# A change to a kernel

A Trainium2 kernel in Tile for eight cores. Each change is traced through the code before it is run; then its result is given, and at the end why.

## The inputs

From the reference program:

~~~python
D_MODEL = 2048
BATCH = 1
SEQ = 256
DEPTH = 1
DA_HEADS = 8
DA_HEAD_DIM = 64
DA_V_DIM = 2 * DA_HEAD_DIM
NSA_HEADS = 16
NSA_KV_GROUPS = 4
NSA_HEADS_PER_GROUP = NSA_HEADS // NSA_KV_GROUPS
NSA_HEAD_DIM = 64
CMP_BLOCK = 32
CMP_STRIDE = 16
CMP_HIDDEN = 256
SLC_BLOCK = 64
SLC_TOPK = 16
N_LOCAL_BLOCKS = 2
WINDOW = 512
Q_BLOCK = 128
REL_BUCKETS = 32
REL_MAX_DIST = 128
REL_HEADS = DA_HEADS + NSA_HEADS
PEER_HEADS = 8
PEER_NKEYS = 128
PEER_EXPERTS = PEER_NKEYS * PEER_NKEYS
PEER_KEY_DIM = 128
PEER_TOPK = 16
PEER_CHUNK = 128
DN_ALPHA = (2 * DEPTH) ** 0.25
DN_BETA = (8 * DEPTH) ** -0.25
LN_EPS = 1e-5
NEG = -1e30
FORCE_SCORE = 1e4
DA_QK_W = DA_HEADS * 2 * DA_HEAD_DIM
DA_V_W = DA_HEADS * DA_V_DIM
NSA_Q_W = NSA_HEADS * NSA_HEAD_DIM
NSA_KV_W = NSA_KV_GROUPS * NSA_HEAD_DIM
NSA_GATE_W = 3 * NSA_HEADS
IN_SIZES = (DA_QK_W, DA_QK_W, DA_V_W, NSA_Q_W, NSA_KV_W, NSA_KV_W, NSA_KV_W, NSA_KV_W, NSA_KV_W, NSA_KV_W, NSA_GATE_W, D_MODEL, D_MODEL)
~~~

The reference program's inputs, by name, type and shape, before any split over the cores:

~~~text
x: bfloat16 [1, 256, 2048]
w_in: bfloat16 [1, 2048, 9776]
da_lam_q: bfloat16 [1, 2, 64]
da_lam_k: bfloat16 [1, 2, 64]
da_subln_g: bfloat16 [1, 128]
cmp_pe_k: bfloat16 [1, 32, 64]
cmp_w1_k: bfloat16 [1, 2048, 256]
cmp_w2_k: bfloat16 [1, 256, 64]
cmp_pe_v: bfloat16 [1, 32, 64]
cmp_w1_v: bfloat16 [1, 2048, 256]
cmp_w2_v: bfloat16 [1, 256, 64]
w_branch_da: bfloat16 [1, 1024, 2048]
w_branch_nsa: bfloat16 [1, 1024, 2048]
w_out: bfloat16 [1, 2048, 2048]
ln1_g: bfloat16 [1, 2048]
ln1_b: bfloat16 [1, 2048]
peer_wq: bfloat16 [1, 2048, 1024]
peer_subkey1: bfloat16 [1, 128, 64]
peer_subkey2: bfloat16 [1, 128, 64]
peer_u: bfloat16 [1, 16384, 2048]
peer_v: bfloat16 [1, 16384, 2048]
ln2_g: bfloat16 [1, 2048]
ln2_b: bfloat16 [1, 2048]
rel_bias: bfloat16 [32, 24]
~~~

## The kernel

This version passes the check below. Parts that the changes do not touch are left out, as marked.

~~~python
import numpy as np
import concourse.bass as bass
from concourse import mybir
BF = mybir.dt.bfloat16
F32 = mybir.dt.float32
U32 = mybir.dt.uint32
AF = mybir.ActivationFunctionType
ALU = mybir.AluOpType
AX = mybir.AxisListType
GROUPS = [list(range(8))]
AXES = ("core_a", "core_b", "hbm")
ALPHA = 2.0 ** 0.25
NEG = -1e30
EPS = 1e-5
GC = 2.0 * 0.7978845608028654
# ... lines 16 to 41 left out
    for qt in range(2):
# ... lines 43 to 59 left out
def kernel(tc, ins, outs):
    nc = tc.nc
    V, S, P, T, Q = nc.vector, nc.scalar, nc.gpsimd, nc.tensor, nc.sync
# ... lines 63 to 68 left out
    with tc.sbuf_pool(name="keep", bufs=1) as kp, tc.sbuf_pool(name="ring", bufs=1) as rg:
# ... lines 70 to 74 left out
        def big(shape):
            return rg.tile(shape, BF, name="big", bufs=5)
        cst = kp.tile([128, 768], BF, name="cst")
        ident = cst[:, 0:128]
# ... lines 79 to 85 left out
        xT = big([128, 16, 256])
        oT = kp.tile([128, 2, 256], BF, name="oT")
        sg = kp.tile([128, 4, 256], BF, name="sg")
# ... lines 89 to 96 left out
        one = kp.tile([128, 1], F32, name="one")
# ... lines 98 to 102 left out
            def tile(self, shape, dt, name):
                return pq.tile(shape, dt, name=name, bufs=self.NB[name])
        pp = PS()
        front = tc.sbuf_pool(name="front", bufs=1)
        fp = front.__enter__()
        S.preload_act_table_set("natural_log_exp_and_others")
        ET = mybir.EngineType
        xn = [slot([128, 2048]) for _ in range(2)]
        lqk = fp.tile([128, 2, 2, 64], BF, name="lqk")
        subg = fp.tile([128, 1], BF, name="subg")
        pen = fp.tile([32, 2, 64], BF, name="pen")
        with tc.manual_schedule(engines={ET.Pool, ET.SP}):
# ... lines 115 to 123 left out
            bps = pp.tile([3, 384], F32, name="acc")
# ... lines 125 to 131 left out
        def wl(parts, dep=False):
            t = slot([128, 16, 128])
            o = 0
            for c0, n in parts:
                ld = Q.dma_start(out=t[:, :, o:o + n], in_=col(w_in, c0, n))
                if dep:
                    tc.add_manual_dep(ld.ins, vw.ins.name, mybir.DependencyInfo(
                        mybir.DependencyClass.Sync, mybir.DependencyReason.DATA), reason="bias first")
# ... lines 140 to 143 left out
        wkv = wl([(kvoff(0), 64), (kvoff(1), 64)])
        wqd = wl([(pid * 128, 128)], dep=True)
        wkd = wl([(pid * 128 + 1024, 128)])
        wv = big([128, 16, 256])
        Q.dma_start(out=wv[:, :, 0:128], in_=col(w_in, pid * 128 + 2048, 128))
        w1 = []
        for l8 in range(4):
# ... lines 151 to 154 left out
            w1.append(t)
        wqn = wl([(pid * 128 + 3072, 128)])
        wkk = wl([(kvoff(2), 64), (kvoff(4), 64)])
        wgs = fp.tile([128, 16, 6], BF, name="wgs")
        Q.dma_start(out=wgs[:], in_=col(w_in, pid * 6 + 5632, 6))
        Q.dma_start(out=wv[:, :, 128:192], in_=col(w_in, kvoff(3), 64))
        Q.dma_start(out=wv[:, :, 192:256], in_=col(w_in, kvoff(5), 64))
        wmg = [[], []]
        wb = []
        for b in range(2):
            for hk in range(2):
                t = slot([128, 8, 256])
                Q.dma_start(out=t[:], in_=w_in[hk * 1024:hk * 1024 + 1024, bass.ds(pid * 256 + (5680 + 2048 * b), 256)]
                            .rearrange("(k p) c -> p k c", p=128))
                wmg[b].append(t)
        for nm in ("w_branch_da", "w_branch_nsa"):
            t = kp.tile([128, 8, 256], BF, name=nm + "_s")
            Q.dma_start(out=t[:], in_=ins[nm][0].rearrange("(k p) c -> p k c", p=128))
            wb.append(t)
        uns = []
        def uload(n):
            for _ in range(n):
# ... lines 177 to 179 left out
                uns.append(un)
        uload(2)
        wo = kp.tile([128, 16, 256], BF, name="wo")
        for hk in range(2):
            Q.dma_start(out=wo[:, hk * 8:hk * 8 + 8, :],
                        in_=ins["w_out"][0][hk * 1024:hk * 1024 + 1024, :].rearrange("(k p) c -> p k c", p=128))
        uload(6)
        wq = kp.tile([128, 16, 128], BF, name="wq")
        Q.dma_start(out=wq[:], in_=ins["peer_wq"][0].rearrange("(k p) c -> p k c", p=128))
        subgf = fp.tile([128, 1], F32, name="subgf")
        P.tensor_copy(out=subgf[:], in_=subg[:])
        w2k = fp.tile([128, 2, 64], BF, name="w2k")
# ... lines 192 to 203 stand in the diff
                    S.copy(xT[:, g * 8:g * 8 + 8, tt * 128:(tt + 1) * 128], tp[:])
        def projT(lhs):
            ps = pp.tile([128, 256], F32, name="acc")
# ... lines 207 to 230 stand in the diff
            return d
        def softmax(ls, nm):
            mxn = fp.tile([128, 2], F32, name="mx" + nm)
            pr = fp.tile([128, 2, 256], BF, name="pr" + nm)
            sm = fp.tile([128, 2], F32, name="sm" + nm)
            for m in range(2):
                nk = ls[m].shape[-1]
# ... lines 238 to 244 stand in the diff
            T.matmul(lm[:, 0:nk], lhsT=q[64 * m:64 * m + 64, qs], rhs=k[64 * m:64 * m + 64, 0:nk],
# ... lines 246 to 264 stand in the diff
            d1 = diag(w2_[:], f"d1{qt}")
            wt_ps = pp.tile([128, 2, 128], F32, name="wtp")
            for kb in range(nkb):
                T.matmul(wt_ps[:, kb, :], lhsT=pr[:, 0, kb * 128:kb * 128 + 128], rhs=d0[:], start=True, stop=False)
# ... lines 269 to 274 stand in the diff
            junk = fp.tile([128, 128], BF, name="junk")
            ssq = fp.tile([128, 1], F32, name=f"ssq{qt}")
            S.activation(out=junk[:], in_=o_ps[:], func=AF.Square, accum_out=ssq[:])
            S.activation(out=ssq[:], in_=ssq[:], func=AF.Ln, scale=1.0 / 128.0, bias=epst[:])
# ... lines 279 to 287 stand in the diff
                inc = cc.remote_dma_broadcast_einops(dst, src, remote_sem=sem, repeat=repeat)
                cc.wait_inc(sem, inc, acquire=[dst])
        def alltoall(dst, src, rearrange, **kw):
            with tc.collective(replica_groups=GROUPS, shared_outs=[dst], sems=1) as cc:
# ... lines 292 to 434 stand in the diff
        lno = kp.tile([128, 2, 2], BF, name="lno")
        P.dma_start(out=lno[:, 0, :], in_=ins["ln1_g"][0][bass.ds(pid * 256, 256)].rearrange("(k p) -> p k", p=128))
        P.dma_start(out=lno[:, 1, :], in_=ins["ln1_b"][0][bass.ds(pid * 256, 256)].rearrange("(k p) -> p k", p=128))
# ... lines 438 to 458 stand in the diff
        uTs = []
        def ut(n, both=True):
            for _ in range(n):
                e, g = len(uTs) // 2, len(uTs) % 2
                if g == 0:
                    uT = rg.tile([128, 16, 128], BF, name="uT", bufs=NU)
                else:
                    uT = uTs[-1]
                tp = pp.tile([128, 8, 128], BF, name="ut")
                for k in range(8):
                    T.transpose(tp[:, k, :], uns[e][:, (g * 8 + k) * 128:(g * 8 + k + 1) * 128], ident)
                if both and g == 0:
                    V.tensor_copy(uT[:, 0:8, :], tp[:])
                else:
                    S.copy(uT[:, g * 8:g * 8 + 8, :], tp[:])
                uTs.append(uT)
        mx = mp.tile([128, 2, 256], BF, name="mx")
        mall = big([128, 8, 2, 256])
        bps2 = [pp.tile([128, 2, 256], F32, name="acc") for _ in range(2)]
        def branch(jt, b):
            for c in range(8):
                T.matmul(bps2[jt][:, b, :], lhsT=wb[b][:, c, jt * 128:jt * 128 + 128], rhs=oall[:, b, c, :],
# ... lines 481 to 483 left out
        t0 = mp.tile([128, 2, 256], F32, name="t0")
        for jt in range(2):
            V.tensor_tensor(out=t0[:, jt, :], in0=bps2[jt][:, 0, :], in1=sg[:, jt, :], op=ALU.mult)
        ut(2)
        for jt in range(2):
            branch(jt, 1)
            t1 = mp.tile([128, 256], F32, name="t1")
            V.tensor_tensor(out=t1[:], in0=bps2[jt][:, 1, :], in1=sg[:, 2 + jt, :], op=ALU.mult)
            V.tensor_tensor(out=mx[:, jt, :], in0=t0[:, jt, :], in1=t1[:], op=ALU.add)
        allgather(mall[:], mx[:], "R p b f -> S p R b f")
        lnof = kp.tile([128, 2, 2], F32, name="lnof")
        V.tensor_copy(lnof[:], lno[:])
        xo = f2()
        V.tensor_scalar(out=xo[:], in0=xT[:, bass.ds(pv * 2, 2), :], scalar1=ALPHA, scalar2=None, op0=ALU.mult)
        ut(6)
        zz = mp.tile([128, 2, 2, 256], BF, name="zz")
        zf = f2()
        zps = [pp.tile([128, 256], F32, name="acc") for _ in range(2)]
        sps = pp.tile([1, 512], F32, name="tp")
        for kb in range(2):
            for jt in range(2):
                for k in range(8):
                    T.matmul(zps[jt][:], lhsT=wo[:, 2 * k + kb, jt * 128:jt * 128 + 128], rhs=mall[:, k, kb, :],
                             start=(kb == 0 and k == 0), stop=(kb == 1 and k == 7))
        for jt in range(2):
            V.tensor_tensor(out=zf[:, jt, :], in0=xo[:, jt, :], in1=zps[jt][:], op=ALU.add)
            S.activation(out=zz[:, jt, 1, :], in_=zf[:, jt, :], func=AF.Square)
            V.tensor_copy(zz[:, jt, 0, :], zf[:, jt, :])
        for jt in range(2):
            T.matmul(sps[:], lhsT=ones[:], rhs=zz[:, jt].rearrange("p a t -> p (a t)"), start=(jt == 0), stop=(jt == 1))
        st = mp.tile([1, 512], F32, name="st")
# ... lines 515 to 541 stand in the diff
            if e % 2 == 0 and k0 == 0:
                aps[e // 2] = pp.tile([128, 2, 256], F32, name=("log", "log", "wtp")[e // 2 % 3])
            ps = aps[e // 2]
            for k in range(k0, k1):
                T.matmul(ps[:, e % 2, :], lhsT=uTs[2 * e][:, k, :], rhs=hT[:, k, :], start=(k == 0), stop=(k == 15))
        def gelu(p):
            S.activation(out=ga[:, 2 * p:2 * p + 2, :], in_=aps[p][:], func=AF.Gelu_apprx_tanh)
        qps = pp.tile([128, 256], F32, name="acc")
        for k in range(16):
            T.matmul(qps[:], lhsT=wq[:, k, :], rhs=hT[:, k, :], start=(k == 0), stop=(k == 15))
        qh = mp.tile([128, 256], BF, name="qh")
        V.tensor_copy(qh[:], qps[:])
        um(0, 0, 5)
        sc = mp.tile([128, 4, 128], F32, name="f2", bufs=4)
        for hf in range(2):
            scp = pp.tile([128, 2, 128], F32, name="acc")
            for tt in range(2):
                T.matmul(scp[:, tt, :], lhsT=qh[64 * hf:64 * hf + 64, tt * 128:tt * 128 + 128],
                         rhs=skT[64 * hf:64 * hf + 64, :], start=True, stop=True)
            S.copy(sc[:, hf::2, :], scp[:])
        um(0, 5, 16)
        sc2 = mp.tile([128, 4, 128], F32, name="f2", bufs=4)
        tv = mp.tile([128, 4, 16], F32, name="tv")
        ti = mp.tile([128, 4, 16], U32, name="ti")
# ... lines 566 to 577 left out
        cand = f2()
        cand2 = f2()
        for tt in range(2):
            V.tensor_tensor(out=cand[:, tt, :].rearrange("p (a b) -> p a b", a=16),
                            in0=tv[:, 2 * tt, :].unsqueeze(2).to_broadcast([128, 16, 16]),
                            in1=tv[:, 2 * tt + 1, :].unsqueeze(1).to_broadcast([128, 16, 16]), op=ALU.add)
        cv = mp.tile([128, 2, 16], F32, name="cv")
        ci = mp.tile([128, 2, 16], U32, name="ci")
        top16([(cand[:, tt, :], cand2[:, tt, :], cv[:, tt, :], ci[:, tt, :]) for tt in range(2)])
        ncm = mp.tile([128, 2], F32, name="ncm")
        V.tensor_scalar(out=ncm[:], in0=cv[:, :, 0], scalar1=-1.0, scalar2=None, op0=ALU.mult)
        tif = mp.tile([128, 4, 16], F32, name="tif")
        V.tensor_copy(tif[:], ti[:])
        cab = mp.tile([128, 2, 2, 16], U32, name="cab")
        V.tensor_scalar(out=cab[:, 0], in0=ci[:], scalar1=4, scalar2=None, op0=ALU.logical_shift_right)
        V.tensor_scalar(out=cab[:, 1], in0=ci[:], scalar1=15, scalar2=None, op0=ALU.bitwise_and)
        cabf = mp.tile([128, 2, 2, 16], F32, name="cabf")
# ... lines 595 to 598 left out
            eq = mp.tile([128, 2, 16, 16], F32, name="f2", bufs=4)
# ... lines 600 to 615 left out
        for tt in range(2):
            S.activation(out=ge[:, tt, :], in_=cv[:, tt, :], func=AF.Exp, bias=ncm[:, tt:tt + 1],
                         accum_out=gs[:, tt:tt + 1])
        V.reciprocal(gs[:], gs[:])
        V.tensor_tensor(out=rt[:, :, 2, :], in0=ge[:], in1=gs[:].unsqueeze(2).to_broadcast([128, 2, 16]), op=ALU.mult)
# ... lines 621 to 623 left out
        ut(2, False)
        rtT = mp.tile([48, 8, 2, 16], BF, name="rtT")
        rps = pp.tile([48, 2, 128], BF, name="tp")
        for tt in range(2):
            T.transpose(rps[:, tt, :], rt[:, tt].rearrange("p c k -> p (c k)"), ident)
        V.tensor_copy(rtT[:].rearrange("p s a t -> p a s t"), rps[:].rearrange("p a (s t) -> p a s t", s=8))
        rD = mp.tile([128, 3, 32], BF, name="rD")
        alltoall(rD[:], rtT[:].rearrange("p s a t -> p (s a t)"), "R (c k) (S t) -> S (R k) c t",
# ... lines 632 to 634 left out
        ut(2, False)
        rf = mp.tile([128, 3, 32], F32, name="rf")
        V.tensor_copy(rf[:], rD[:])
        Gbuf = big([128, 2, 8, 16, 16])
        Grbuf = big([128, 2, 8, 16, 16])
        def gbuild(q4):
            a, q2 = q4 // 4, q4 % 4
            gp = pp.tile([128, 4, 128], F32, name="acc")
            for j in range(4):
                t = q4 * 4 + j
                oa = mp.tile([128, 128], BF, name="oa", bufs=6)
                ob = mp.tile([128, 128], BF, name="ob", bufs=6)
                V.tensor_scalar(out=oa[:], in0=iota, scalar1=rf[:, 0, t:t + 1], scalar2=rf[:, 2, t:t + 1],
                                op0=ALU.is_equal, op1=ALU.mult)
                V.tensor_scalar(out=ob[:], in0=iota, scalar1=rf[:, 1, t:t + 1], scalar2=None, op0=ALU.is_equal)
                T.matmul(gp[:, j, :], lhsT=ob[:], rhs=oa[:], start=True, stop=True)
            S.copy(Gbuf[:, a, :, :, 4 * q2:4 * q2 + 4].rearrange("p s i t -> p t (s i)"), gp[:])
            if q2 == 3:
                alltoall(Grbuf[:, a].rearrange("p r i t -> p r (i t)"), Gbuf[:, a].rearrange("p r i t -> p r (i t)"),
                         "R p S f -> S p R f")
        def gmul(a):
            for e4 in range(4):
                o = ga[:, 4 * e4:4 * e4 + 4, 128 * a:128 * a + 128].rearrange("p e (r t) -> p e r t", r=8)
                V.tensor_tensor(out=o, in0=o, in1=Grbuf[:, a, :, 4 * e4:4 * e4 + 4, :].rearrange("p r e t -> p e r t"),
                                op=ALU.mult)
        for e in range(6, 14):
            um(e)
            if e < 8:
                ut(2, False)
            if e % 2 == 1:
                gelu(e // 2)
            for g in ((0,), (1, 2), (3,), (4, 5), (6,), (7,), (), ())[e - 6]:
                gbuild(g)
        um(14)
        um(15)
# ... lines 670 to 687 stand in the diff
        vts = []
        for e in range(16):
            vt = slot([128, 2048]) if e < NA else rg.tile([128, 2048], BF, name="uT", bufs=NU)
            Q.dma_start(out=vt[:], in_=ins["peer_v"][0][e * 128:(e + 1) * 128, :])
            vts.append(vt)
        pbc = tc.psum_pool(name="psb", bufs=1, reuse_waits="tile")
        pb = pbc.__enter__()
        def expert_out(tt, e0, e1):
            for e in range(e0, e1):
                for c in range(4):
                    T.matmul(yps[tt][c][:], lhsT=ga[:, e, tt * 128:tt * 128 + 128],
                             rhs=vts[e][:, c * 512:(c + 1) * 512], start=(e == 0), stop=(e == 15))
        yo = [mp.tile([128, 256], BF, name=f"yo{tt}") for tt in range(2)]
        def reduce(tt):
            yb = rg.tile([128, 2048], BF, name="uT", bufs=NU)
            for c in range(4):
                if c % 2 == 0:
                    V.tensor_copy(yb[:, c * 512:(c + 1) * 512], yps[tt][c][:])
                else:
                    S.copy(yb[:, c * 512:(c + 1) * 512], yps[tt][c][:])
            with tc.collective(replica_groups=GROUPS, shared_outs=[yo[tt][:]], shared_ins=[yb[:]], sems=1) as cc:
                (sem,) = cc.sems
                inc = cc.remote_dma_broadcast_einops(yo[tt][:], yb[:], remote_sem=sem,
                                                     reduce="R (S t) (q c) -> S (t q) c", op=ALU.add,
                                                     sizes={"q": 8, "S": 8})
                cc.wait_inc(sem, inc, acquire=[yo[tt][:]], acquire_for_writing=[yb[:]])
        def norm(tt):
            y = mp.tile([128, 256], F32, name=f"y{tt}")
            sts = mp.tile([128, 2], F32, name=f"sts{tt}")
            jk = mp.tile([128, 256], BF, name="jk")
            V.scalar_tensor_tensor(out=y[:], in0=yo[tt][:], scalar=1.0, in1=hres[:, tt, :],
                                   op0=ALU.mult, op1=ALU.add, accum_out=sts[:, 0:1])
            S.activation(out=jk[:], in_=y[:], func=AF.Square, accum_out=sts[:, 1:2])
            mps = pb.tile([128, 2], F32, name=f"y{tt}0")
            T.matmul(mps[:], lhsT=blk[:], rhs=sts[:], start=True, stop=True)
            mm = mp.tile([128, 2], F32, name=f"mm{tt}")
            V.tensor_copy(mm[:], mps[:])
            vr = mp.tile([128, 1], F32, name=f"vr{tt}")
            V.tensor_tensor(out=vr[:], in0=mm[:, 0:1], in1=mm[:, 0:1], op=ALU.mult)
            V.tensor_tensor(out=vr[:], in0=mm[:, 1:2], in1=vr[:], op=ALU.subtract)
            S.activation(out=vr[:], in_=vr[:], func=AF.Ln, bias=epst[:])
            S.activation(out=vr[:], in_=vr[:], func=AF.Exp, scale=-0.5)
            V.scalar_tensor_tensor(out=y[:], in0=y[:], scalar=mm[:, 0:1], in1=ln2[:, 0, :],
                                   op0=ALU.subtract, op1=ALU.mult)
            yf = mp.tile([128, 256], BF, name=f"yf{tt}")
            V.scalar_tensor_tensor(out=yf[:], in0=y[:], scalar=vr[:], in1=ln2[:, 1, :], op0=ALU.mult, op1=ALU.add)
            yall = rg.tile([128, 8, 256], BF, name="uT", bufs=NU)
# ... lines 735 to 742 stand in the diff
        norm(0)
        expert_out(1, 9, 16)
        reduce(1)
        norm(1)
        man.__exit__(None, None, None)
        pbc.__exit__(None, None, None)
        mid.__exit__(None, None, None)
~~~

## The check

Each version is built for the chip and then run in the instruction-level simulator with its race detector on. The run must end, and the outputs must be finite and agree with the reference within bounds. A version can fail by a data race, a semaphore race, a deadlock, NaN or inf, wrong values, a read of memory that it has not written, or a refusal by the build. The simulator fills memory that was never written with NaN and refuses most reads of bytes that still belong to an earlier tile. Tile gives a tile its slot at its first write; tiles of one tag take their slots in the order in which the code first writes them, while other ready work may be reordered; a deadlock over slots is found when the kernel is built.

## Change 1, to the kernel above

~~~diff
--- before.py
+++ after.py
@@ -192,12 +192,14 @@
         P.dma_start(out=w2k[:], in_=ins["cmp_w2_k"][0].rearrange("(k p) d -> p k d", p=128))
         w2v = fp.tile([128, 2, 64], BF, name="w2v")
         P.dma_start(out=w2v[:], in_=ins["cmp_w2_v"][0].rearrange("(k p) d -> p k d", p=128))
+        man = tc.manual_schedule(engines={ET.PE, ET.Activation, ET.DVE})
+        man.__enter__()
         for tt in range(2):
             for g in range(2):
                 tp = pp.tile([128, 8, 128], BF, name="log")
                 for k in range(8):
-                    kk = g * 8 + k
-                    T.transpose(tp[:, k, :], xn[tt][:, kk * 128:(kk + 1) * 128], ident)
+                    kk_ = g * 8 + k
+                    T.transpose(tp[:, k, :], xn[tt][:, kk_ * 128:(kk_ + 1) * 128], ident)
                 if g == 0:
                     V.tensor_copy(xT[:, g * 8:g * 8 + 8, tt * 128:(tt + 1) * 128], tp[:])
                 else:
@@ -207,24 +209,6 @@
             for k in range(16):
                 T.matmul(ps[:], lhsT=lhs(k), rhs=xT[:, k, :], start=(k == 0), stop=(k == 15))
             return ps
-        ps = projT(lambda k: wkv[:, k, :])
-        kB = fp.tile([128, 272], BF, name="kB")
-        kA = fp.tile([128, 256], BF, name="kA")
-        V.tensor_copy(kB[:, 0:256], ps[:])
-        S.copy(kA[:, 0:240], ps[:, 0:240])
-        ps = projT(lambda k: wqd[:, k, :])
-        qd = fp.tile([128, 256], BF, name="qd")
-        V.tensor_scalar(out=qd[:], in0=ps[:], scalar1=0.125, scalar2=None, op0=ALU.mult)
-        ps = projT(lambda k: wkd[:, k, :])
-        kd = fp.tile([128, 256], BF, name="kd")
-        S.copy(kd[:], ps[:])
-        vn = fp.tile([128, 2, 256], BF, name="vn")
-        for tt in range(2):
-            ps = pp.tile([128, 128], F32, name="acc")
-            for k in range(16):
-                T.matmul(ps[:], lhsT=xT[:, k, tt * 128:(tt + 1) * 128], rhs=wv[:, k, 0:128],
-                         start=(k == 0), stop=(k == 15))
-            V.tensor_copy(vn[:, tt, 0:128], ps[:])
         def diag(scal, nm):
             d = fp.tile([128, 128], BF, name=nm)
             V.tensor_scalar(out=d[:], in0=ident, scalar1=scal, scalar2=None, op0=ALU.mult)
@@ -238,7 +222,6 @@
                 V.tensor_reduce(out=mxn[:, m:m + 1], in_=ls[m], axis=AX.X, op=ALU.max, negate=True)
                 S.activation(out=pr[:, m, 0:nk], in_=ls[m], func=AF.Exp,
                              bias=mxn[:, m:m + 1], accum_out=sm[:, m:m + 1])
-            V.reciprocal(sm[:], sm[:])
             return pr, sm
         def logits(nk, qs, q, k, m, tr):
             lm = pp.tile([128, 256], F32, name="log")
@@ -246,19 +229,44 @@
                      start=True, stop=False)
             T.matmul(lm[:, 0:nk], lhsT=anti, rhs=trev[:, tr, 256 - nk:256], start=False, stop=True)
             return lm[:, 0:nk]
-        lpr = fp.tile([128, 2, 64], F32, name="lpr")
-        V.tensor_tensor(out=lpr[:], in0=lqk[:, 0], in1=lqk[:, 1], op=ALU.mult)
-        lsm = fp.tile([128, 2], F32, name="lsm")
-        V.tensor_reduce(out=lsm[:], in_=lpr[:], axis=AX.X, op=ALU.add)
-        S.activation(out=lsm[:], in_=lsm[:], func=AF.Exp)
+        def qsl(qt):
+            return slice(qt * 128, qt * 128 + 128)
         nlam = fp.tile([128, 1], F32, name="nlam")
-        V.tensor_tensor(out=nlam[:], in0=lsm[:, 1:2], in1=lsm[:, 0:1], op=ALU.subtract)
-        V.tensor_scalar(out=nlam[:], in0=nlam[:], scalar1=-0.2, scalar2=None, op0=ALU.add)
-        for qt in range(2):
+        qd = fp.tile([128, 256], BF, name="qd")
+        kd = fp.tile([128, 256], BF, name="kd")
+        qnf = fp.tile([128, 256], F32, name="qnf")
+        qn = fp.tile([128, 256], BF, name="qn")
+        qsw = fp.tile([128, 256], BF, name="qsw")
+        kk = fp.tile([128, 256], BF, name="kk")
+        vn = fp.tile([128, 2, 256], BF, name="vn")
+        gsg = fp.tile([128, 2, 6], F32, name="gsg")
+        kB = fp.tile([128, 272], BF, name="kB")
+        kA = fp.tile([128, 256], BF, name="kA")
+        def proj_v(c0):
+            for tt in range(2):
+                ps = pp.tile([128, 128], F32, name="acc")
+                for k in range(16):
+                    T.matmul(ps[:], lhsT=xT[:, k, tt * 128:(tt + 1) * 128], rhs=wv[:, k, c0:c0 + 128],
+                             start=(k == 0), stop=(k == 15))
+                if tt == 0:
+                    V.tensor_copy(vn[:, tt, c0:c0 + 128], ps[:])
+                else:
+                    S.copy(vn[:, tt, c0:c0 + 128], ps[:])
+        def lam():
+            lpr = fp.tile([128, 2, 64], F32, name="lpr")
+            V.tensor_tensor(out=lpr[:], in0=lqk[:, 0], in1=lqk[:, 1], op=ALU.mult)
+            lsm = fp.tile([128, 2], F32, name="lsm")
+            V.tensor_reduce(out=lsm[:], in_=lpr[:], axis=AX.X, op=ALU.add)
+            S.activation(out=lsm[:], in_=lsm[:], func=AF.Exp)
+            V.tensor_tensor(out=nlam[:], in0=lsm[:, 1:2], in1=lsm[:, 0:1], op=ALU.subtract)
+            V.tensor_scalar(out=nlam[:], in0=nlam[:], scalar1=-0.2, scalar2=None, op0=ALU.add)
+        def da(qt):
             nkb = qt + 1
             nk = 128 * nkb
-            qs = slice(qt * 128, qt * 128 + 128)
+            qs = qsl(qt)
             pr, rs = softmax([logits(nk, qs, qd, kd, m, 0) for m in range(2)], f"d{qt}")
+            yield
+            V.reciprocal(rs[:], rs[:])
             w2_ = fp.tile([128, 1], F32, name=f"w2_{qt}")
             V.tensor_tensor(out=w2_[:], in0=rs[:, 1:2], in1=nlam[:], op=ALU.mult)
             d0 = diag(rs[:, 0:1], f"d0{qt}")
@@ -269,6 +277,7 @@
                 T.matmul(wt_ps[:, kb, :], lhsT=pr[:, 1, kb * 128:kb * 128 + 128], rhs=d1[:], start=False, stop=True)
             wt = fp.tile([128, 2, 128], BF, name=f"wt{qt}")
             V.tensor_copy(wt[:, 0:nkb, :], wt_ps[:, 0:nkb, :])
+            yield
             o_ps = pp.tile([128, 128], F32, name="tp")
             for kb in range(nkb):
                 T.matmul(o_ps[:], lhsT=wt[:, kb, :], rhs=vn[:, kb, 0:128], start=(kb == 0), stop=(kb == nkb - 1))
@@ -279,9 +288,133 @@
             S.activation(out=ssq[:], in_=ssq[:], func=AF.Exp, scale=-0.5)
             on = fp.tile([128, 128], BF, name=f"on{qt}")
             V.tensor_scalar(out=on[:], in0=o_ps[:], scalar1=ssq[:], scalar2=0.8, op0=ALU.mult, op1=ALU.mult)
+            yield
             ot_ps = pp.tile([128, 128], BF, name="wtp")
             T.transpose(ot_ps[:], on[:], ident)
             V.tensor_scalar(out=oT[:, 0, qs], in0=ot_ps[:], scalar1=subgf[:], scalar2=None, op0=ALU.mult)
+            yield
+        cm = {}
+        def cmp():
+            hp = fp.tile([16, 2, 256], F32, name="hp")
+            pss = [pp.tile([16, 256], F32, name="ut") for _ in range(2)]
+            for l in range(32):
+                src = kA if l < 16 else kB
+                for i in range(2):
+                    T.matmul(pss[i][:], lhsT=src[64 * i:64 * i + 64, l:l + 241:16],
+                             rhs=w1[l // 8][64 * i:64 * i + 64, l % 8, :], start=(l == 0), stop=(l == 31))
+                if l % 8 == 7:
+                    yield
+            V.tensor_copy(hp[:, 0, :], pss[0][:])
+            S.copy(hp[:, 1, :], pss[1][:])
+            yield
+            hps = pp.tile([128, 4, 16], F32, name="tp")
+            for i in range(2):
+                for j in range(2):
+                    T.matmul(hps[:, i * 2 + j, 0:15], lhsT=hp[:, i, j * 128:(j + 1) * 128], rhs=sel16[:, 0:15],
+                             start=True, stop=True)
+            hx = fp.tile([128, 4, 15], F32, name="hx")
+            V.tensor_copy(hx[:], hps[:, :, 0:15])
+            hu = fp.tile([128, 4, 15], F32, name="hu")
+            V.tensor_tensor(out=hu[:], in0=hx[:], in1=hx[:], op=ALU.mult)
+            V.tensor_scalar(out=hu[:], in0=hu[:], scalar1=0.044715, scalar2=1.0, op0=ALU.mult, op1=ALU.add)
+            V.tensor_tensor(out=hu[:], in0=hu[:], in1=hx[:], op=ALU.mult)
+            V.tensor_scalar(out=hu[:], in0=hu[:], scalar1=-50.0, scalar2=None, op0=ALU.max)
+            S.activation(out=hu[:], in_=hu[:], func=AF.Exp, scale=-GC)
+            V.tensor_scalar(out=hu[:], in0=hu[:], scalar1=1.0, scalar2=None, op0=ALU.add)
+            V.reciprocal(hu[:], hu[:])
+            hTk = fp.tile([128, 2, 15], F32, name="hTk")
+            V.tensor_tensor(out=hTk[:], in0=hu[:, 0:2], in1=hx[:, 0:2], op=ALU.mult)
+            hTv = fp.tile([128, 2, 15], BF, name="hTv")
+            V.tensor_tensor(out=hTv[:], in0=hu[:, 2:4], in1=hx[:, 2:4], op=ALU.mult)
+            yield
+            kps = pp.tile([128, 16], F32, name="tp")
+            for j in range(2):
+                T.matmul(kps[:, 0:15], lhsT=w2kf[:, j].rearrange("p a d -> p (a d)"), rhs=hTk[:, j, :],
+                         start=(j == 0), stop=(j == 1))
+            kcc = fp.tile([128, 16], F32, name="kcc")
+            V.tensor_copy(kcc[:, 0:15], kps[:, 0:15])
+            vps = pp.tile([15, 64], F32, name="wtp")
+            for j in range(2):
+                T.matmul(vps[:], lhsT=hTv[:, j, :], rhs=w2v[:, j, :], start=(j == 0), stop=(j == 1))
+            vcc = fp.tile([15, 64], BF, name="vcc")
+            S.copy(vcc[:], vps[:])
+            cm["k"], cm["v"] = kcc, vcc
+            yield
+            lcps = pp.tile([128, 2, 2, 16], F32, name="tp")
+            for qt in range(2):
+                for i in range(2):
+                    T.matmul(lcps[:, qt, i, 0:15], lhsT=qnf[64 * i:64 * i + 64, qsl(qt)],
+                             rhs=kcc[64 * i:64 * i + 64, 0:15], start=True, stop=True)
+            lcs = fp.tile([128, 2, 2, 15], F32, name="lcs")
+            for qt in range(2):
+                V.tensor_tensor(out=lcs[:, qt], in0=lcps[:, qt, :, 0:15],
+                                in1=cst[:, 384 + 16 * qt:384 + 16 * qt + 15].unsqueeze(1).to_broadcast([128, 2, 15]),
+                                op=ALU.add)
+            cmx = fp.tile([128, 4], F32, name="cmx")
+            lv = lcs[:].rearrange("p a b c -> p (a b) c")
+            V.tensor_reduce(out=cmx[:], in_=lv, axis=AX.X, op=ALU.max)
+            V.tensor_tensor(out=lv, in0=lv, in1=cmx[:].unsqueeze(2).to_broadcast([128, 4, 15]), op=ALU.subtract)
+            S.activation(out=lv, in_=lv, func=AF.Exp)
+            yield
+            pcb = fp.tile([128, 4, 16], BF, name="pcb")
+            for qt in range(2):
+                V.tensor_tensor(out=pcb[:, 2 * qt:2 * qt + 2, 0:15], in0=lcs[:, qt],
+                                in1=cst[:, 416 + 16 * qt:416 + 16 * qt + 15].unsqueeze(1).to_broadcast([128, 2, 15]),
+                                op=ALU.mult)
+            csm = fp.tile([128, 4], F32, name="csm")
+            V.tensor_reduce(out=csm[:], in_=pcb[:, :, 0:15], axis=AX.X, op=ALU.add)
+            V.tensor_scalar(out=csm[:], in0=csm[:], scalar1=1e-30, scalar2=None, op0=ALU.max)
+            V.reciprocal(csm[:], csm[:])
+            V.tensor_tensor(out=csm[:].rearrange("p (a b) -> p a b", a=2), in0=csm[:].rearrange("p (a b) -> p a b", a=2),
+                            in1=gsg[:, :, 0::3], op=ALU.mult)
+            cps = pp.tile([16, 4, 128], F32, name="wtp")
+            for g in range(4):
+                dc = diag(csm[:, g:g + 1], f"dc{g}")
+                T.matmul(cps[0:15, g, :], lhsT=pcb[:, g, 0:15], rhs=dc[:], start=True, stop=True)
+            pct = fp.tile([16, 4, 128], BF, name="pct")
+            S.copy(pct[0:15], cps[0:15])
+            cm["p"] = pct
+            yield
+        pts = [fp.tile([128, 2, 2, 2, 128], BF, name=f"pt{qt}") for qt in range(2)]
+        def nsa(qt, i):
+            nkb = qt + 1
+            nk = 128 * nkb
+            pr, rs = softmax([logits(nk, qsl(qt), qn if b == i else qsw, kk, b, 1 + i) for b in range(2)], f"n{i}{qt}")
+            yield
+            V.reciprocal(rs[:], rs[:])
+            V.tensor_tensor(out=rs[:], in0=rs[:], in1=gsg[:, qt, 3 * i + 1:3 * i + 3], op=ALU.mult)
+            p_ps = pp.tile([128, 2, 2, 128], F32, name="wtp" if i == 0 else "tp")
+            for b in range(2):
+                db = diag(rs[:, b:b + 1], f"db{i}{b}")
+                for kb in range(nkb):
+                    T.matmul(p_ps[:, b, kb, :], lhsT=pr[:, b, kb * 128:kb * 128 + 128], rhs=db[:],
+                             start=True, stop=True)
+            if i == 0:
+                V.tensor_copy(pts[qt][:, i, :, 0:nkb, :], p_ps[:, :, 0:nkb, :])
+            else:
+                S.copy(pts[qt][:, i, :, 0:nkb, :], p_ps[:, :, 0:nkb, :])
+            yield
+        def nsa_out(qt):
+            nkb = qt + 1
+            on_ps = pp.tile([128, 128], F32, name="ut")
+            for i in range(2):
+                oo = on_ps[64 * i:64 * i + 64, :]
+                for b in range(2):
+                    for kb in range(nkb):
+                        T.matmul(oo, lhsT=vn[:, kb, 128 + 64 * b:192 + 64 * b], rhs=pts[qt][:, i, b, kb, :],
+                                 start=(b == 0 and kb == 0), stop=False)
+                T.matmul(oo, lhsT=cm["v"][:], rhs=cm["p"][0:15, 2 * qt + i, :], start=False, stop=True)
+            if qt == 0:
+                V.tensor_copy(oT[:, 1, qsl(qt)], on_ps[:])
+            else:
+                S.copy(oT[:, 1, qsl(qt)], on_ps[:])
+        def gate(b, jt):
+            ps = projT(lambda k: wmg[b][k // 8][:, k % 8, jt * 128:jt * 128 + 128])
+            sge = fp.tile([128, 256], F32, name="sge", bufs=2)
+            V.tensor_scalar(out=sge[:], in0=ps[:], scalar1=-80.0, scalar2=None, op0=ALU.max)
+            S.activation(out=sge[:], in_=sge[:], func=AF.Exp, scale=-1.0)
+            S.activation(out=sge[:], in_=sge[:], func=AF.Ln, bias=one[:])
+            S.activation(out=sg[:, b * 2 + jt, :], in_=sge[:], func=AF.Exp, scale=-1.0)
         def allgather(dst, src, repeat):
             with tc.collective(replica_groups=GROUPS, shared_outs=[dst], sems=1) as cc:
                 (sem,) = cc.sems
@@ -292,143 +425,23 @@
                 (sem,) = cc.sems
                 inc = cc.remote_dma_broadcast_einops(dst, src, remote_sem=sem, rearrange=rearrange, **kw)
                 cc.wait_inc(sem, inc, acquire=[dst])
-        oall = big([128, 2, 8, 256])
-        allgather(oall[:, 0], oT[:, 0, :], "R p f -> S p R f")
+        ps = projT(lambda k: wkv[:, k, :])
+        V.tensor_copy(kB[:, 0:256], ps[:])
+        S.copy(kA[:, 0:240], ps[:, 0:240])
         pps = pp.tile([128, 32], BF, name="tp")
         T.transpose(pps[:], pen[:].rearrange("p a d -> p (a d)"), ident[0:32, 0:32])
         V.tensor_copy(kA[:, 240:256], pps[:, 0:16])
         V.tensor_copy(kB[:, 256:272], pps[:, 16:32])
-        hp = fp.tile([16, 2, 256], F32, name="hp")
-        pss = [pp.tile([16, 256], F32, name="acc") for _ in range(2)]
-        for l in range(32):
-            src = kA if l < 16 else kB
-            for i in range(2):
-                T.matmul(pss[i][:], lhsT=src[64 * i:64 * i + 64, l:l + 241:16],
-                         rhs=w1[l // 8][64 * i:64 * i + 64, l % 8, :], start=(l == 0), stop=(l == 31))
-        V.tensor_copy(hp[:, 0, :], pss[0][:])
-        S.copy(hp[:, 1, :], pss[1][:])
+        ps = projT(lambda k: wqd[:, k, :])
+        V.tensor_scalar(out=qd[:], in0=ps[:], scalar1=0.125, scalar2=None, op0=ALU.mult)
+        lam()
+        ps = projT(lambda k: wkd[:, k, :])
+        S.copy(kd[:], ps[:])
         sel16 = fp.tile([16, 16], F32, name="sel16")
         V.tensor_copy(sel16[:], cst[0:16, 464:480])
-        hps = pp.tile([128, 4, 16], F32, name="tp")
-        for i in range(2):
-            for j in range(2):
-                T.matmul(hps[:, i * 2 + j, 0:15], lhsT=hp[:, i, j * 128:(j + 1) * 128], rhs=sel16[:, 0:15],
-                         start=True, stop=True)
-        hx = fp.tile([128, 4, 15], F32, name="hx")
-        V.tensor_copy(hx[:], hps[:, :, 0:15])
-        hu = fp.tile([128, 4, 15], F32, name="hu")
-        V.tensor_tensor(out=hu[:], in0=hx[:], in1=hx[:], op=ALU.mult)
-        V.tensor_scalar(out=hu[:], in0=hu[:], scalar1=0.044715, scalar2=1.0, op0=ALU.mult, op1=ALU.add)
-        V.tensor_tensor(out=hu[:], in0=hu[:], in1=hx[:], op=ALU.mult)
-        V.tensor_scalar(out=hu[:], in0=hu[:], scalar1=-50.0, scalar2=None, op0=ALU.max)
-        S.activation(out=hu[:], in_=hu[:], func=AF.Exp, scale=-GC)
-        V.tensor_scalar(out=hu[:], in0=hu[:], scalar1=1.0, scalar2=None, op0=ALU.add)
-        V.reciprocal(hu[:], hu[:])
-        hT = fp.tile([128, 2, 15], F32, name="hTk")
-        V.tensor_tensor(out=hT[:], in0=hu[:, 0:2], in1=hx[:, 0:2], op=ALU.mult)
-        hTv = fp.tile([128, 2, 15], BF, name="hTv")
-        V.tensor_tensor(out=hTv[:], in0=hu[:, 2:4], in1=hx[:, 2:4], op=ALU.mult)
         w2kf = fp.tile([128, 2, 2, 64], F32, name="w2kf")
         P.tensor_copy(out=w2kf[:, :, 0, :], in_=w2k[:])
         P.tensor_copy(out=w2kf[:, :, 1, :], in_=w2k[:])
-        kps = pp.tile([128, 16], F32, name="acc")
-        for j in range(2):
-            T.matmul(kps[:, 0:15], lhsT=w2kf[:, j].rearrange("p a d -> p (a d)"), rhs=hT[:, j, :],
-                     start=(j == 0), stop=(j == 1))
-        kcc = fp.tile([128, 16], F32, name="kcc")
-        V.tensor_copy(kcc[:, 0:15], kps[:, 0:15])
-        vps = pp.tile([15, 64], F32, name="acc")
-        for j in range(2):
-            T.matmul(vps[:], lhsT=hTv[:, j, :], rhs=w2v[:, j, :], start=(j == 0), stop=(j == 1))
-        vcc = fp.tile([15, 64], BF, name="vcc")
-        V.tensor_copy(vcc[:], vps[:])
-        ps = projT(lambda k: wqn[:, k, :])
-        qnf = fp.tile([128, 256], F32, name="qnf")
-        V.tensor_scalar(out=qnf[:], in0=ps[:], scalar1=0.125, scalar2=None, op0=ALU.mult)
-        qn = fp.tile([128, 256], BF, name="qn")
-        S.copy(qn[:], qnf[:])
-        ps = pp.tile([128, 256], F32, name="acc")
-        T.matmul(ps[:], lhsT=cst[:, 512:640], rhs=qn[:], start=True, stop=True)
-        qsw = fp.tile([128, 256], BF, name="qsw")
-        V.tensor_copy(qsw[:], ps[:])
-        ps = projT(lambda k: wkk[:, k, :])
-        kk = fp.tile([128, 256], BF, name="kk")
-        S.copy(kk[:], ps[:])
-        gsg = fp.tile([128, 2, 6], F32, name="gsg")
-        ps = pp.tile([128, 2, 8], F32, name="acc")
-        for tt in range(2):
-            for k in range(16):
-                T.matmul(ps[:, tt, 0:6], lhsT=xT[:, k, tt * 128:(tt + 1) * 128], rhs=wgs[:, k, :],
-                         start=(k == 0), stop=(k == 15))
-        S.activation(out=gsg[:], in_=ps[:, :, 0:6], func=AF.Exp, scale=-1.0)
-        V.tensor_scalar(out=gsg[:], in0=gsg[:], scalar1=1.0, scalar2=None, op0=ALU.add)
-        V.reciprocal(gsg[:], gsg[:])
-        for tt in range(2):
-            ps = pp.tile([128, 128], F32, name="acc")
-            for k in range(16):
-                T.matmul(ps[:], lhsT=xT[:, k, tt * 128:(tt + 1) * 128], rhs=wv[:, k, 128:256],
-                         start=(k == 0), stop=(k == 15))
-            V.tensor_copy(vn[:, tt, 128:256], ps[:])
-        pts = []
-        for qt in range(2):
-            nkb = qt + 1
-            nk = 128 * nkb
-            qs = slice(qt * 128, qt * 128 + 128)
-            pt = fp.tile([128, 2, 2, 2, 128], BF, name=f"pt{qt}")
-            for i in range(2):
-                pr, rs = softmax([logits(nk, qs, qn if b == i else qsw, kk, b, 1 + i) for b in range(2)], f"n{i}{qt}")
-                V.tensor_tensor(out=rs[:], in0=rs[:], in1=gsg[:, qt, 3 * i + 1:3 * i + 3], op=ALU.mult)
-                p_ps = pp.tile([128, 2, 2, 128], F32, name="wtp")
-                for b in range(2):
-                    db = diag(rs[:, b:b + 1], f"db{i}{b}")
-                    for kb in range(nkb):
-                        T.matmul(p_ps[:, b, kb, :], lhsT=pr[:, b, kb * 128:kb * 128 + 128], rhs=db[:],
-                                 start=True, stop=True)
-                if i == 0:
-                    V.tensor_copy(pt[:, i, :, 0:nkb, :], p_ps[:, :, 0:nkb, :])
-                else:
-                    S.copy(pt[:, i, :, 0:nkb, :], p_ps[:, :, 0:nkb, :])
-            pts.append(pt)
-        for qt in range(2):
-            nkb = qt + 1
-            qs = slice(qt * 128, qt * 128 + 128)
-            lcs = fp.tile([128, 2, 15], F32, name=f"lcs{qt}")
-            for i in range(2):
-                lc = pp.tile([128, 16], F32, name="log")
-                T.matmul(lc[:, 0:15], lhsT=qnf[64 * i:64 * i + 64, qs], rhs=kcc[64 * i:64 * i + 64, 0:15],
-                         start=True, stop=True)
-                V.tensor_tensor(out=lcs[:, i, :], in0=lc[:, 0:15],
-                                in1=cst[:, 384 + 16 * qt:384 + 16 * qt + 15], op=ALU.add)
-            cmx = fp.tile([128, 2], F32, name=f"cmx{qt}")
-            V.tensor_reduce(out=cmx[:], in_=lcs[:], axis=AX.X, op=ALU.max, negate=True)
-            pc = fp.tile([128, 2, 15], F32, name=f"pc{qt}")
-            for i in range(2):
-                S.activation(out=pc[:, i, :], in_=lcs[:, i, :], func=AF.Exp, bias=cmx[:, i:i + 1])
-            pcb = fp.tile([128, 2, 16], BF, name=f"pcb{qt}")
-            V.tensor_tensor(out=pcb[:, :, 0:15], in0=pc[:],
-                            in1=cst[:, 416 + 16 * qt:416 + 16 * qt + 15].unsqueeze(1).to_broadcast([128, 2, 15]),
-                            op=ALU.mult)
-            csm = fp.tile([128, 2], F32, name=f"csm{qt}")
-            V.tensor_reduce(out=csm[:], in_=pcb[:, :, 0:15], axis=AX.X, op=ALU.add)
-            V.tensor_scalar(out=csm[:], in0=csm[:], scalar1=1e-30, scalar2=None, op0=ALU.max)
-            V.reciprocal(csm[:], csm[:])
-            V.tensor_tensor(out=csm[:], in0=csm[:], in1=gsg[:, qt, 0::3], op=ALU.mult)
-            cps = pp.tile([16, 2, 128], F32, name="wtp")
-            for i in range(2):
-                dc = diag(csm[:, i:i + 1], f"dc{i}{qt}")
-                T.matmul(cps[0:15, i, :], lhsT=pcb[:, i, 0:15], rhs=dc[:], start=True, stop=True)
-            pct = fp.tile([16, 2, 128], BF, name=f"pct{qt}")
-            V.tensor_copy(pct[0:15], cps[0:15])
-            on_ps = pp.tile([128, 128], F32, name="tp")
-            for i in range(2):
-                oo = on_ps[64 * i:64 * i + 64, :]
-                for b in range(2):
-                    for kb in range(nkb):
-                        T.matmul(oo, lhsT=vn[:, kb, 128 + 64 * b:192 + 64 * b], rhs=pts[qt][:, i, b, kb, :],
-                                 start=(b == 0 and kb == 0), stop=False)
-                T.matmul(oo, lhsT=vcc[:], rhs=pct[0:15, i, :], start=False, stop=True)
-            S.copy(oT[:, 1, qs], on_ps[:])
-        allgather(oall[:, 1], oT[:, 1, :], "R p f -> S p R f")
         sk = kp.tile([128, 2, 64], BF, name="sk")
         P.dma_start(out=sk[:, 0, :], in_=ins["peer_subkey1"][0])
         P.dma_start(out=sk[:, 1, :], in_=ins["peer_subkey2"][0])
@@ -438,21 +451,65 @@
         ln2 = kp.tile([128, 2, 256], BF, name="ln2")
         for i, nm in enumerate(("ln2_g", "ln2_b")):
             P.dma_start(out=ln2[:, i, :], in_=ins[nm][0].rearrange("(o q c) -> o q c", o=1, q=8).to_broadcast([16, 8, 256]))
-        for b in range(2):
-            for jt in range(2):
-                ps = projT(lambda k: wmg[b][k // 8][:, k % 8, jt * 128:jt * 128 + 128])
-                sge = fp.tile([128, 256], F32, name="sge", bufs=2)
-                V.tensor_scalar(out=sge[:], in0=ps[:], scalar1=-80.0, scalar2=None, op0=ALU.max)
-                S.activation(out=sge[:], in_=sge[:], func=AF.Exp, scale=-1.0)
-                S.activation(out=sge[:], in_=sge[:], func=AF.Ln, bias=one[:])
-                S.activation(out=sg[:, b * 2 + jt, :], in_=sge[:], func=AF.Exp, scale=-1.0)
+        da0, da1, cg = da(0), da(1), cmp()
+        proj_v(0)
+        next(da0)
+        next(cg)
+        next(da1)
+        next(cg)
+        next(da0)
+        next(cg)
+        next(da0)
+        next(da1)
+        next(cg)
+        next(da0)
+        next(da1)
+        next(cg)
+        ps = projT(lambda k: wqn[:, k, :])
+        V.tensor_scalar(out=qnf[:], in0=ps[:], scalar1=0.125, scalar2=None, op0=ALU.mult)
+        S.activation(out=qn[:], in_=ps[:], func=AF.Copy, scale=0.125)
+        next(da1)
+        oall = big([128, 2, 8, 256])
+        allgather(oall[:, 0], oT[:, 0, :], "R p f -> S p R f")
+        next(cg)
+        ps = pp.tile([128, 256], F32, name="acc")
+        T.matmul(ps[:], lhsT=cst[:, 512:640], rhs=qn[:], start=True, stop=True)
+        V.tensor_copy(qsw[:], ps[:])
+        ps = projT(lambda k: wkk[:, k, :])
+        S.copy(kk[:], ps[:])
+        n = [[nsa(qt, i) for i in range(2)] for qt in range(2)]
+        next(cg)
+        next(n[0][0])
+        next(cg)
+        ps = pp.tile([128, 2, 8], F32, name="acc")
+        for tt in range(2):
+            for k in range(16):
+                T.matmul(ps[:, tt, 0:6], lhsT=xT[:, k, tt * 128:(tt + 1) * 128], rhs=wgs[:, k, :],
+                         start=(k == 0), stop=(k == 15))
+        V.tensor_scalar(out=gsg[:], in0=ps[:, :, 0:6], scalar1=-80.0, scalar2=None, op0=ALU.max)
+        S.activation(out=gsg[:], in_=gsg[:], func=AF.Exp, scale=-1.0)
+        V.tensor_scalar(out=gsg[:], in0=gsg[:], scalar1=1.0, scalar2=None, op0=ALU.add)
+        V.reciprocal(gsg[:], gsg[:])
+        next(n[0][1])
+        next(cg)
+        next(n[0][0])
+        next(n[1][0])
+        proj_v(128)
+        next(n[0][1])
+        next(n[1][1])
+        nsa_out(0)
+        gate(0, 0)
+        next(n[1][0])
+        next(n[1][1])
+        nsa_out(1)
+        allgather(oall[:, 1], oT[:, 1, :], "R p f -> S p R f")
+        gate(0, 1)
+        gate(1, 0)
+        gate(1, 1)
         front.__exit__(None, None, None)
         mid = tc.sbuf_pool(name="mid", bufs=1, reuse_waits="tile")
         mp = mid.__enter__()
         uload(8)
-        ET = mybir.EngineType
-        man = tc.manual_schedule(engines={ET.PE, ET.Activation, ET.DVE})
-        man.__enter__()
         pv = nc.vector.partition_id()
         def f2():
             return mp.tile([128, 2, 256], F32, name="f2", bufs=4)
@@ -515,27 +572,31 @@
         V.tensor_copy(st[:], sps[:])
         sall = mp.tile([8, 512], F32, name="sall")
         allgather(sall[:], st[:], "R p f -> S (R p) f")
-        ut(4)
+        ut(2)
         bps = pp.tile([128, 2, 256], F32, name="acc")
         T.matmul(bps[:].rearrange("p a t -> p (a t)"), lhsT=avg8[:], rhs=sall[:], start=True, stop=True)
         var = mp.tile([128, 256], F32, name="var")
         S.activation(out=var[:], in_=bps[:, 0, :], func=AF.Square)
-        V.tensor_tensor(out=zf[:], in0=zf[:], in1=bps[:, 0:1, :].to_broadcast([128, 2, 256]), op=ALU.subtract)
         V.tensor_tensor(out=var[:], in0=bps[:, 1, :], in1=var[:], op=ALU.subtract)
         S.activation(out=var[:], in_=var[:], func=AF.Ln, bias=epst[:])
         S.activation(out=var[:], in_=var[:], func=AF.Exp, scale=-0.5)
+        V.tensor_tensor(out=zf[:], in0=zf[:], in1=bps[:, 0:1, :].to_broadcast([128, 2, 256]), op=ALU.subtract)
         hb = mp.tile([128, 2, 256], BF, name="hb")
         hT = big([128, 16, 256])
         for b in range(2):
             V.tensor_tensor(out=zf[:, b, :], in0=zf[:, b, :], in1=var[:], op=ALU.mult)
-            V.tensor_scalar(out=hb[:, b, :], in0=zf[:, b, :], scalar1=lnof[:, 0, b:b + 1],
-                            scalar2=lnof[:, 1, b:b + 1], op0=ALU.mult, op1=ALU.add)
+            if b == 0:
+                S.activation(out=hb[:, b, :], in_=zf[:, b, :], func=AF.Identity, scale=lnof[:, 0, b:b + 1],
+                             bias=lnof[:, 1, b:b + 1])
+            else:
+                V.tensor_scalar(out=hb[:, b, :], in0=zf[:, b, :], scalar1=lnof[:, 0, b:b + 1],
+                                scalar2=lnof[:, 1, b:b + 1], op0=ALU.mult, op1=ALU.add)
         allgather(hT[:].rearrange("p (r b) f -> p r b f", b=2), hb[:], "R p b f -> S p R b f")
         skp = pp.tile([128, 128], BF, name="tp")
         T.transpose(skp[:], sk[:].rearrange("p a d -> p (a d)"), ident)
         skT = mp.tile([128, 128], BF, name="skT")
         V.tensor_copy(skT[:], skp[:])
-        ut(6)
+        ut(8)
         ga = big([128, 16, 256])
         aps = {}
         def um(e, k0=0, k1=16):
@@ -670,18 +731,6 @@
         gelu(7)
         S.preload_act_table_set("natural_log_exp_and_others")
         gmul(0)
-        hres = f2()
-        hq = mp.tile([128, 16, 136], BF, name="hq")
-        P.memset(hq[:], 0.0)
-        hps2 = pp.tile([128, 2, 256], F32, name="tp")
-        for tt in range(2):
-            V.tensor_copy(hq[:, :, 7:135:8],
-                          hT[:].rearrange("p k (a t) -> p k a t", a=2)[:, :, tt, bass.ds(pv * 16, 16)])
-            for j in range(2):
-                for q in range(8):
-                    T.matmul(hps2[:, tt, j * 128:j * 128 + 128], lhsT=hq[:, 2 * q + j, 7 - q:135 - q], rhs=ident,
-                             start=(q == 0), stop=(q == 7))
-        S.activation(out=hres[:], in_=hps2[:], func=AF.Copy, scale=ALPHA)
         blk = mp.tile([128, 128], F32, name="blk")
         V.tensor_copy(blk[:], cst[:, 640:768])
         psum.__exit__(None, None, None)
@@ -735,8 +784,22 @@
             allgather(yall[:], yf[:], "R p f -> S p R f")
             Q.dma_start(out=outs[0][0][tt * 128:(tt + 1) * 128, :].rearrange("(r t) (q c) -> (t q) r c", r=8, q=8),
                         in_=yall[:])
-        yps = [[pb.tile([128, 512], F32, name=f"y{tt}{c}") for c in range(4)] for tt in range(2)]
-        expert_out(0, 0, 16)
+        yps = [[pb.tile([128, 512], F32, name=f"y0{c}") for c in range(4)]]
+        expert_out(0, 0, 6)
+        hres = f2()
+        hq = mp.tile([128, 16, 136], BF, name="hq")
+        P.memset(hq[:], 0.0)
+        hps2 = pb.tile([128, 2, 256], F32, name="y10")
+        for tt in range(2):
+            V.tensor_copy(hq[:, :, 7:135:8],
+                          hT[:].rearrange("p k (a t) -> p k a t", a=2)[:, :, tt, bass.ds(pv * 16, 16)])
+            for j in range(2):
+                for q in range(8):
+                    T.matmul(hps2[:, tt, j * 128:j * 128 + 128], lhsT=hq[:, 2 * q + j, 7 - q:135 - q], rhs=ident,
+                             start=(q == 0), stop=(q == 7))
+        S.activation(out=hres[:], in_=hps2[:], func=AF.Copy, scale=ALPHA)
+        expert_out(0, 6, 16)
+        yps.append([pb.tile([128, 512], F32, name=f"y1{c}") for c in range(4)])
         gmul(1)
         reduce(0)
         expert_out(1, 0, 9)
~~~

### Trace

1. Hunks in order.
   - H1: `man` (PE, Activation, DVE) now opens before the transposes; `kk` is renamed `kk_`.
   - H2: the early projections go.
   - H3: `reciprocal` leaves `softmax`.
   - H4 to H6: `da` becomes a generator; `cmp`, `nsa`, `nsa_out` and `gate` are new. Tags `log`, `wtp`, `tp`, `ut`, `acc`; both query tiles share `lcps`, `lcs`, `pcb`, `csm`, `cps`, `pct`.
   - H7, H8: straight-line code becomes a hand-interleaved `next(...)` sequence; `gsg` gains a clamp.
   - H9: `ut` counts become 2 and 8; `hb[:, 0]` moves to ScalarE.
   - H10, H11: `hres`/`hq`/`hps2` move behind `expert_out(0, 0, 6)`, with `hps2` under tag `y10`; the `yps[1]` tiles are made later.

2. Do the generators run in a usable order? `da` has four yields. The `da0` calls give logits, `wt`, `o_ps`, `ot`. The `da1` calls give logits after `cg` 1, `wt` after `da0`'s third, `o_ps` after `da0`'s fourth, and `ot` after the `qn` lines. `allgather(oall[:, 0], oT[:, 0, :]...` stands after the fourth `next(da1)`, so both halves of `oT[:, 0]` are written. `cmp` yields at l = 7, 15, 23, 31, then after `hp`, `hTk`/`hTv`, `vcc`, the exponentials and `pct`: nine yields, and nine `next(cg)` are written. The eighth reads `qnf`, written before the sixth. The ninth reads `gsg`, written just before. `nsa_out(0)` comes after `cm["p"]`, `proj_v(128)` and both second halves of `n[0]`.

3. Names used in closures: `sel16` and `w2kf` are bound before the first `next(cg)`. `hp` is written in the fifth call and read in the sixth. The transposes' loop variable is `kk_`, so the tile `kk` stands apart. `V.reciprocal(rs[:], rs[:])` opens the second part of both `da` and `nsa`, so no user of `sm` loses its reciprocal.

4. Could the fixed PE order deadlock on PSUM slots? The counts `NB` are left out. Two `log` tiles of one softmax are held together, as before; they end with `Exp`, in the same generator part. The two `ut` tiles of `pss` are held from `cg` 1 to 5, and no other `ut` allocation falls between: the next is `nsa_out(0)`. Each `tp` or `wtp` tile is read out in the part that fills it, before the next of that tag. In `cg` 7, `kps` is `tp` and `vps` is `wtp`, both drained there. This closes without `NB`, since the passing code already held two `acc` tiles as `bps2` and `um` writes into `log`, and two `ut` tiles are the only new pairing. How many `ut` buffers exist stands in a left-out line; if it were one, the pair would block.

5. Weight slots: the load order is `xn`, `wkv`, `wqd`, `wkd`, four `w1`, `wqn`, `wkk`, four `wmg`, then `uns`. PE's use order is transposes, `wkv`, `wqd`, `wkd`, `w1` 0 to 3 (`cg` 1 to 4), `wqn`, `wkk`, gates (0,0) to (1,1), `ut`. It is monotone, so no earlier slot waits on a later load.

6. The shared compression tiles. `pcb[:, 2 * qt:2 * qt + 2, 0:15]` and `csm` index 2·qt + i; `gsg[:, :, 0::3]` seen as (qt, i) matches, and so does `cm["p"][0:15, 2 * qt + i, :]`. Column 15 of `pcb`, `kcc` and `lcps` is unwritten, but every read stops at 15. Subtracting the maximum before `Exp` equals the old bias form.

7. PSUM writes by row group. Does any new tile take writes from both row halves of the array? `pss[i]` uses partitions 64·i, but each i has its own tile. `logits` takes one m per tile. Now `lcps = pp.tile([128, 2, 2, 16], F32, name="tp")`: 64 fp32, 256 bytes, one bank. The loop issues
   - qt 0, i 0: `lhsT=qnf[0:64, 0:128]`, `rhs=kcc[0:64, 0:15]`, bytes 0 to 59;
   - qt 0, i 1: `qnf[64:128, 0:128]`, `kcc[64:128, 0:15]`, bytes 64 to 123;
   - qt 1, i 0: rows 0 to 63 again, bytes 128 to 187;
   - qt 1, i 1: rows 64 to 127, bytes 192 to 251.

   Each has K = 64 and M = 128, so the row tiles are at 0 and 64, all four quadrants are written, and the bank is one. The columns are disjoint, but the collision rule of the Trainium skill's PSUM page is by bank × quadrant, not by address.

8. Does anything order the four? The PSUM page says that different row tiles may not access one bank at the same time, that software must see to it, and that such a pair measured error 1004 at 4 or more columns; here there are 15. The TensorE page says that matmuls in different row groups run concurrently, starting about 4 ns apart. They complete in program order, but that does not keep their writes apart in time. Tile gives two TensorE instructions queue order only, and its stated exception is exactly two row tiles writing one bank. The removed code had `lc = pp.tile([128, 16], F32, name="log")` inside the i loop, one tile per row half. `scp`, allocated per `hf`, does the same. Nothing printed puts a wait between the i = 0 and i = 1 matmuls; both depend only on `qnf` and `kcc`, ready long before the second.

9. Similar cases. `on_ps` puts i = 0 and 1 on output partitions 0 and 64 with K = 128 at row start 0: different column tiles and partitions, which the same page allows. `cps`, `p_ps` and `hps` contract from partition 0. `hps2` has K = 128; its groups close one at a time, so each `first_mm` clears only bits of finished columns.

10. H9: `hb[:, 0]` by `AF.Identity` with `[128, 1]` fp32 scale and bias is a legal ACTIVATE. `ut` sums to ten both before and after. H11: `hps2` fills bank `y10` (2 KiB) while `yps[0]` accumulates in `y00` to `y03`. `S.activation(out=hres...` reads it before `expert_out(1, 0, 9)` first writes the next `y10`. `hT` stays in its `big` slot longer, but no printed `big` tile is allocated after `Grbuf`.

11. Forecast. Values, generator order and slots hold on the printed lines. The one fault met is in `lcps`: matmuls from row tiles 0 and 64 write one bank with nothing between them, a PSUM bank conflict that precedes any output. What remains open is whether the check models row-tile concurrency on TensorE; if it does not, the version passes.

Verdict before the run: it fails with a data race (chance of passing: 37 in 100).

### Result

The version failed with a data race.

~~~text
concourse.bass_interp.WorkerRaceCondition: Worker process crashed during simulation: 1 (exit code 1), 2 (exit code 1), 3 (exit code 1), 4 (exit code 1), 5 (exit code 1), 6 (exit code 1), 7 (exit code 1), 8 (exit code 1)
Worker 1 raised bass_rust.PsumBankConflict: PSUM bank conflict (core 0): PE WRITE(tp_631) and the earlier PE WRITE(tp_631) both use PSUM bank 4, partitions 0-31, and nothing orders them: the earlier instruction is PE instruction #479 and engine PE is only synchronized with PE instructions through #466. PSUM collision: two Tensor Engine matmuls from different row tiles (stationary operands at SBUF partitions 0 and 64, tiling mode 64x128) write the same PSUM bank quadrant (partitions 0-127 and 0-127) without ordering. The PE array runs different row tiles of one tiling mode concurrently; on trn2 [cut]
Prior Instruction I-632 :  PE Matmult wait:S[DVE_88]>=50 out=[dt.float32@tp_631_set:[[64, 128], [1, 15]]] in=[dt.float32@kcc_611_set:[[16, 64], [1, 15]], dt.float32@qnf_271_set:[[256, 64], [1, 128]]] start_tensor_calc=True stop_tensor_calc=True tile_size=(64, 128) tile_position=(0, 0)  layer=timed_kernel
Current Instruction I-633 :  PE Matmult out=[dt.float32@tp_631_set+16:[[64, 128], [1, 15]]] in=[dt.float32@kcc_611_set+1024:[[16, 64], [1, 15]], dt.float32@qnf_271_set+16384:[[256, 64], [1, 128]]] start_tensor_calc=True stop_tensor_calc=True tile_size=(64, 128) tile_position=(64, 0)  layer=timed_kernel
Prior Instruction Traceback:
File "kernel.py", line 483, in kernel
next(cg)
File "kernel.py", line 346, in cmp
T.matmul(lcps[:, qt, i, 0:15], lhsT=qnf[64 * i:64 * i + 64, qsl(qt)],
~~~

## Trying a fix

Steps 7 and 8 of the trace found it: tp_631 is `lcps`; I-632 (i = 0) and I-633 (i = 1, offset +16) write bank 4 from row tiles (0, 0) and (64, 0), while PE is synchronized only through #466, before #479. Each row half needs its own tile.

~~~diff
--- before.py
+++ after.py
@@ -341,13 +341,13 @@
             cm["k"], cm["v"] = kcc, vcc
             yield
-            lcps = pp.tile([128, 2, 2, 16], F32, name="tp")
+            lcps = [pp.tile([128, 2, 16], F32, name="ut") for _ in range(2)]
             for qt in range(2):
                 for i in range(2):
-                    T.matmul(lcps[:, qt, i, 0:15], lhsT=qnf[64 * i:64 * i + 64, qsl(qt)],
+                    T.matmul(lcps[i][:, qt, 0:15], lhsT=qnf[64 * i:64 * i + 64, qsl(qt)],
                              rhs=kcc[64 * i:64 * i + 64, 0:15], start=True, stop=True)
             lcs = fp.tile([128, 2, 2, 15], F32, name="lcs")
-            for qt in range(2):
-                V.tensor_tensor(out=lcs[:, qt], in0=lcps[:, qt, :, 0:15],
-                                in1=cst[:, 384 + 16 * qt:384 + 16 * qt + 15].unsqueeze(1).to_broadcast([128, 2, 15]),
+            for i in range(2):
+                V.tensor_tensor(out=lcs[:, :, i, :], in0=lcps[i][:, :, 0:15],
+                                in1=cst[:, 384:416].rearrange("p (a b) -> p a b", a=2)[:, :, 0:15],
                                 op=ALU.add)
             cmx = fp.tile([128, 4], F32, name="cmx")
~~~

Two live tiles never share a bank, and each now takes one row half only. The tag `ut` already holds the pair `pss`, drained in the fifth `cmp` part; its next user is `nsa_out(0)`, after both adds. So two buffers suffice and no PSUM space is added. The mask view keeps columns 384 + 16·qt for each query tile. The remaining risk is a second fault, in the collectives or the moved `hres` block, that the early stop hid. Chance of passing: 80 in 100.

The patched version passed the check.

The run confirms the cure: with one tile per row half, the check finds no bank conflict and no second fault; the patched version was not run on a chip. No wait is put between the matmuls of the two row halves. What it gives up is the single `lcps` tile, and each add now needs both query tiles' matmuls of its `i`. Step 9 clears the similar printed tiles, and none needs mending.

## Why change 1 failed

The rule is that two TensorE matmuls from different row tiles of one tiling mode may not write one PSUM bank × quadrant with nothing to order them. Disjoint columns and queue order do not lift it. It comes from the Trainium skill's PSUM page, and the check enforces it. Before the change `lc` was allocated once per `i`, so each tile took one row half.

A chip would be harmed: that page records error 1004 at 4 or more fp32 columns, and each matmul here writes 15.

The trace in hindsight. The forecast was right, and steps 7 and 8 decided it.

Step 10 holds: `Grbuf` is the last printed `big`. Step 9 is wrong in one number: K = 128 is true of the `vn` matmuls into `on_ps`, but the closing one, `lhsT=cm["v"][:]` with `rhs=cm["p"][0:15, 2 * qt + i, :]`, has K = 15. It also starts at partition 0, so the conclusion stands.

Step 4 says too much in "This closes without `NB`": it rested on that left-out line, as its own last sentence admits, since two live `ut` tiles (`pss`) need at least two buffers. The patched version keeps `pss` and adds a second `ut` pair, so its pass settles that doubt. Step 11's doubt, whether the check models row-tile concurrency, is settled by the message.

To carry over. When a change merges per-half PSUM tiles into one, check whether the matmuls' stationary operands start at different SBUF partitions (here 0 and 64): where such row tiles of one tiling mode write the same 32-partition quadrants, they need separate banks, a wait or an explicit drain, even for disjoint columns.
